# A change to a kernel

A Trainium2 kernel in Tile. Each change is traced through the code before it is run; then its result is given, and at the end why.

## The inputs

From the reference program:

~~~python
D_MODEL = 1024
BATCH = 1
SEQ = 2048
DEPTH = 1
CHUNK = 64
A_HEADS = 4
A_HEAD_DIM = 64
A_WIDTH = A_HEADS * A_HEAD_DIM
SGU_BLOCK = 128
B_WIDTH = 256
CONV_WIDTH = 31
C_HEADS = 8
C_HEAD_DIM = 64
C_WIDTH = C_HEADS * C_HEAD_DIM
DECAY_LORA = 64
ICLR_LORA = 64
MIX_WIDTH = A_WIDTH + B_WIDTH + C_WIDTH
PLE_DIM = 256
C_SHIFT_COLS = 3 * C_WIDTH + DECAY_LORA + ICLR_LORA
IN_COLS = 3 * A_WIDTH + 3 * B_WIDTH + C_SHIFT_COLS + C_WIDTH
RMS_EPS = 1e-6
LN_EPS = 1e-5
GN_EPS = 64e-5
DECAY_SCALE = math.exp(-0.5)
kernel_name = "hybrid_sgu_conformer_rwkv7_stream"
_drawn_inputs = setup_inputs
def setup_inputs(seed: int = 0) -> dict:
    key = jax.random.key(seed)
    ks = jax.random.split(key, 40)
    f32 = jnp.float32
    def nrm(k, shape, scale):
        return jax.random.normal(k, shape, f32) * scale
    def gain(k, shape):
        return 1.0 + 0.05 * jax.random.normal(k, shape, f32)
    L = DEPTH
    return {
        'x': nrm(ks[0], (BATCH, SEQ, D_MODEL), 1.0),
        'p': nrm(ks[1], (DEPTH, BATCH, SEQ, PLE_DIM), 1.0),
        'pre_norm_g': gain(ks[2], (L, D_MODEL)),
        'w_in': nrm(ks[3], (L, D_MODEL, IN_COLS), D_MODEL ** -0.5),
        'sgu_ln_g': gain(ks[4], (L, A_WIDTH)),
        'sgu_ln_b': nrm(ks[5], (L, A_WIDTH), 0.01),
        'sgu_w': nrm(ks[6], (L, A_HEADS, SGU_BLOCK, SGU_BLOCK), SGU_BLOCK ** -0.5),
        'sgu_b': 1.0 + nrm(ks[7], (L, A_HEADS, SGU_BLOCK), 0.1),
        'conv_w': nrm(ks[8], (L, CONV_WIDTH, B_WIDTH), CONV_WIDTH ** -0.5),
        'conv_b': nrm(ks[9], (L, B_WIDTH), 0.01),
        'conv_ln_g': gain(ks[10], (L, B_WIDTH)),
        'conv_ln_b': nrm(ks[11], (L, B_WIDTH), 0.01),
        'pw_w': nrm(ks[12], (L, B_WIDTH, B_WIDTH), B_WIDTH ** -0.5),
        'pw_b': nrm(ks[13], (L, B_WIDTH), 0.01),
        'shift_mu': jax.random.uniform(ks[14], (L, C_SHIFT_COLS), f32),
        'w0': nrm(ks[15], (L, C_WIDTH), 0.5),
        'w_up': nrm(ks[16], (L, DECAY_LORA, C_WIDTH), 0.5 * DECAY_LORA ** -0.5),
        'a0': nrm(ks[17], (L, C_WIDTH), 0.5),
        'a_up': nrm(ks[18], (L, ICLR_LORA, C_WIDTH), 0.5 * ICLR_LORA ** -0.5),
        'k_k': 0.85 + nrm(ks[19], (L, C_WIDTH), 0.05),
        'k_a': gain(ks[20], (L, C_WIDTH)),
        'r_k': nrm(ks[21], (L, C_HEADS, C_HEAD_DIM), 0.1),
        'lnx_g': gain(ks[22], (L, C_WIDTH)),
        'lnx_b': nrm(ks[23], (L, C_WIDTH), 0.01),
        'w_out': nrm(ks[24], (L, MIX_WIDTH, D_MODEL), MIX_WIDTH ** -0.5),
        'post_norm_g': gain(ks[25], (L, D_MODEL)),
        'ple_w': nrm(ks[26], (L, PLE_DIM, D_MODEL), PLE_DIM ** -0.5),
        'ple_gate_w': nrm(ks[27], (L, D_MODEL, D_MODEL), D_MODEL ** -0.5),
        'ple_gate_b': nrm(ks[28], (L, D_MODEL), 0.01),
    }
def setup_inputs(seed=0):
    import zlib
    import numpy as np
    out = dict(_drawn_inputs(seed))
    spreads = {}
    factors = {'sgu_ln_g': 4.287,
     'sgu_ln_b': 46.773,
     'conv_b': 8.0,
     'conv_ln_g': 4.609,
     'conv_ln_b': 59.558,
     'pw_b': 40.9,
     'k_k': 64.0,
     'lnx_b': 30.131,
     'ple_gate_b': 43.271,
     'sgu_b': 4.385,
     'w_up': 4.712,
     'k_a': 5.031,
     'lnx_g': 6.005}
    for name, (base, spread) in spreads.items():
        noise = np.random.default_rng([zlib.crc32(name.encode()), seed]).standard_normal(out[name].shape)
        drawn = base * np.exp(spread * noise) if base else spread * noise
        out[name] = __import__('jax').numpy.asarray(drawn.astype(out[name].dtype))
    for name, factor in factors.items():
        out[name] = (out[name] * factor).astype(out[name].dtype)
    return out
~~~

## The kernel

This version passes the check below. Parts that the changes do not touch are left out, as marked.

~~~python
import heapq
import math
from collections import defaultdict, deque
from contextlib import ExitStack
import concourse.bass as bass
import concourse.tile as tile
from concourse import mybir
from concourse.masks import make_identity
from concourse._compat import with_exitstack
F32 = mybir.dt.float32
F32R = mybir.dt.float32r
AF = mybir.ActivationFunctionType
ALU = mybir.AluOpType
AX = mybir.AxisListType
T = 2048
D = 1024
HT = 1024
DECAY = math.exp(-0.5)
RMS_EPS = 1e-6
LN_EPS = 1e-5
GN_EPS = 64e-5
V_PRE, V_MU, V_W0, V_A0, V_KK, V_KA, V_RK, V_LG, V_LB = 0, 8, 21, 25, 29, 33, 37, 41, 45
V_CB, V_CG, V_CBB, V_PB, V_SG, V_CW = 49, 51, 53, 55, 57, 59
V_N = 59 + 62
BUFS = {"L": 11, "mk": 7, "inv": 5, "w": 6, "jk": 1, "pg": 1, "yc": 2, "yn": 1, "h": 2}
@with_exitstack
def hybrid_kernel(ctx, tc, x, w_in, vecs, wup, pw_w, sgu_wt, sgu_lnb, sgu_b,
                  w_out, post_g, p_t, ple_w, gate_w, gate_b, out):
    nc = tc.nc
    sb = ctx.enter_context(tc.tile_pool(name="sb", bufs=1))
    psp = ctx.enter_context(tc.tile_pool(name="ps", bufs=1, space=bass.MemoryType.PSUM))
    dr = ctx.enter_context(tc.tile_pool(name="dr", bufs=1, space=bass.MemoryType.DRAM))
    ab_s = dr.tile([4, 128, T], F32, name="ab_s")
    ar_s = dr.tile([32, 128, 4, 128], F32, name="ar_s")
    bk_s = dr.tile([32, 128, 4, 2, 64], F32, name="bk_s")
    v_s = dr.tile([T, 2, 4, 64], F32, name="v_s")
    bo_s = dr.tile([4, 128, T], F32, name="bo_s")
    sg_s = dr.tile([4, 128, T], F32, name="sg_s")
    mx_s = dr.tile([T, D], F32, name="mx_s")
    uid = [0]
    def nm(s):
        uid[0] += 1
        return f"{s}{uid[0]}"
    def new(tag, shape=(128, 1024), dt=F32):
        return sb.tile(list(shape), dt, tag=tag, bufs=BUFS[tag], name=nm(tag))
    def at(v):
        tc.cur_priority = int(v * 1000)
    def run(streams):
        heap = []
        for i, g in enumerate(streams):
            heapq.heappush(heap, (next(g), i, g))
        while heap:
            t, i, g = heapq.heappop(heap)
            at(t)
            try:
                heapq.heappush(heap, (next(g), i, g))
            except StopIteration:
                pass
    def zps():
        return psp.tile([128, 1024], F32, tag="z", bufs=2, name=nm("z"))
    def mps(shape=(128, 512), tag="m"):
        return psp.tile(list(shape), F32, tag=tag, bufs=2, name=nm(tag))
    ident = sb.tile([128, 128], F32, name="ident")
    make_identity(nc, ident)
    ones64 = sb.tile([128, 128], F32R, name="ones64")
    onesm = sb.tile([128, 128], F32R, name="onesm")
    mask = sb.tile([128, 128], F32, name="mask")
# ... lines 68 to 73 left out
    for lo in (0, 64):
# ... lines 75 to 83 left out
    tinit = sb.tile([128, 16, 32], F32, name="tinit")
    pick = new("inv", (128, 16, 32))
    nc.gpsimd.memset(tinit, 0.0)
    for dup in range(2):
# ... lines 88 to 93 left out
        else:
            sel = sb.tile([128, 1], F32, name="sel")
# ... lines 96 to 108 left out
    vc = sb.tile([128, V_N], F32, name="vc")
    nc.scalar.copy(vc, vps)
    om = sb.tile([128, 17], F32, name="om")
# ... lines 112 to 115 left out
    def col(i):
        return vc[:, i:i + 1]
    epsr = sb.tile([128, 3], F32, name="epsr")
# ... lines 119 to 121 left out
    warm = sb.tile([128, 1], F32, name="warm")
    nc.scalar.activation(warm, epsr[:, 0:1], AF.Sqrt)
    one1 = sb.tile([1, 64], F32, name="one1")
# ... lines 125 to 149 left out
    zl = sb.tile([128, 13], F32, name="zl")
    halo = sb.tile([128, 2, 30], F32, name="halo")
    nc.gpsimd.memset(halo, 0.0)
    pc = sb.tile([128, 32, 4], F32, name="pc")
    def rstd(dst, src, scale, eps_col, n):
        nc.scalar.activation(dst, src, AF.Sqrt, scale=scale, bias=epsr[:, eps_col:eps_col + 1])
        nc.vector.reciprocal(dst, dst)
    def norm_h(g):
        ssq = sb.tile([128, 4], F32, tag="ssq", bufs=2, name=nm("ssq"))
# ... lines 159 to 165 left out
        rs = sb.tile([128, 4], F32, tag="rs", bufs=2, name=nm("rs"))
# ... lines 167 to 170 left out
    def parts(src):
        hl = [new("mk", dt=F32R) for _ in range(2)]
        nc.scalar.copy(hl[0], src)
        nc.gpsimd.tensor_tensor(out=hl[1], in0=src, in1=hl[0], op=ALU.subtract)
        return hl
    def sums(ps, ones, hls, sl):
        n = 0
        for hl in hls:
            for t in hl:
                nc.tensor.matmul(ps, lhsT=ones, rhs=t[:, sl], start=(n == 0), stop=(n == 2 * len(hls) - 1))
                n += 1
    def recip(t):
        for g in range(4):
            nc.vector.reciprocal(t[:, g * 256:(g + 1) * 256], t[:, g * 256:(g + 1) * 256])
    def build_h(xt):
        h = new("h", (128, 2, 8, 512), F32R)
        for k in range(8):
            tp = mps()
            for i in range(4):
                nc.tensor.transpose(tp[:, i * 128:(i + 1) * 128], xt[i][:, k * 128:(k + 1) * 128], ident)
            nc.scalar.activation(h[:, 0, k, :], tp, AF.Identity, scale=col(V_PRE + k))
            nc.vector.scalar_tensor_tensor(out=h[:, 1, k, :], in0=tp, scalar=col(V_PRE + k),
                                           in1=h[:, 0, k, :], op0=ALU.mult, op1=ALU.subtract)
        return h
    def load_w(ct):
        wr = new("w")
        nc.sync.dma_start(out=wr, in_=w_in[ct])
        ws = [new("w", dt=F32R) for _ in range(2)]
        nc.scalar.copy(ws[0], wr)
        nc.gpsimd.tensor_tensor(out=ws[1], in0=wr, in1=ws[0], op=ALU.subtract)
        return ws
    def gemm1(z, ws, h, g):
        n = 0
        for k in range(8):
            for a, b in ((0, 0), (0, 1), (1, 0)):
                nc.tensor.matmul(z[:, g * 512:(g + 1) * 512], lhsT=ws[a][:, k * 128:(k + 1) * 128],
                                 rhs=h[:, b, k, :], start=(n == 0), stop=(n == 23))
                n += 1
                yield 0.216
    def gemm(z, ws, h, g):
        for _ in gemm1(z, ws, h, g):
            pass
    def shift(j, half, z, tag="L"):
        o = new(tag)
        nc.scalar.activation(o, z, AF.Identity, scale=om[:, j:j + 1])
        nc.vector.scalar_tensor_tensor(out=o[:, 1:], in0=z[:, :HT - 1], scalar=col(V_MU + j), in1=o[:, 1:],
                                       op0=ALU.mult, op1=ALU.add)
        if half == 1:
            nc.vector.scalar_tensor_tensor(out=o[:, 0:1], in0=zl[:, j:j + 1], scalar=col(V_MU + j),
                                           in1=o[:, 0:1], op0=ALU.mult, op1=ALU.add)
        else:
            nc.scalar.copy(zl[:, j:j + 1], z[:, HT - 1:HT])
        return o
    def ch(t):
        return t.rearrange("p (c s) -> p c s", s=64)
    ORDER = [2, 3, 8, 6, 9, 7, 24]
# ... lines 227 to 230 left out
    NG = len(ORDER)
    NT = 6
    TG = {ct: i for i, ct in enumerate(ORDER)}
    W, Z, H, X = {}, {}, {}, {}
    def s_weights():
        for half in range(2):
            for n, ct in enumerate(ORDER):
                if half == 0 or n < NG - NT + 2:
                    yield half * NG + (n - 2.5 if half or n > 1 else n * 0.1 - 0.95)
                    W[half, ct] = load_w(ct)
    def s_x():
        for half in range(2):
            for g in range(2):
                yield half * (NG - 3.5) + 0.1 * g - 1
                X[2 * half + g] = norm_h(2 * half + g)
# ... lines 246 to 265 left out
    def s_lora(half, st):
        b0 = half * NG
        yield b0 + TG[24] + 0.1
        zz = Z[half, 24]
        at(b0 + TG[24] - 5)
        o = shift(12, half, zz, "mk")
        wa = new("pg")
        nc.scalar.activation(wa[0:64, :], o[0:64, :], AF.Tanh)
        nc.vector.tensor_copy(out=wa[64:128, :], in_=o[64:128, :])
        st["wa"] = wa
# ... lines 276 to 296 left out
    def s_prep(half, p, st):
# ... lines 298 to 304 left out
        for g in range(2):
# ... lines 306 to 311 left out
            nc.tensor.matmul(lp, lhsT=wup_t[64:128, p * 128:(p + 1) * 128],
                             rhs=wa[64:128, g * 512:(g + 1) * 512], start=True, stop=True)
            nc.scalar.activation(ic[:, g * 512:(g + 1) * 512], lp, AF.Sigmoid, bias=col(V_A0 + p))
        ep = new("L", (128, 16, 65))
        nc.vector.tensor_tensor_scan(ep.rearrange("p c s -> p (c s)"), rst.rearrange("p c s -> p (c s)"),
                                     sw.rearrange("p c s -> p (c s)"), 0.0, ALU.mult, ALU.add)
        em = new("L")
        nc.scalar.activation(ch(em), ep[:, :, 1:65], AF.Exp, scale=DECAY)
        nc.scalar.activation(ep, ep, AF.Exp, scale=-DECAY)
        nc.scalar.copy(pc[:, 16 * half:16 * half + 16, p], ep[:, :, 64])
        yield b0 + TG[12 + p] + 0.1
        at(b0 + TG[12 + p] - 5)
# ... lines 324 to 331 left out
        for g in range(2):
            sp = mps()
            sums(sp, ones64, [hl], slice(g * 512, (g + 1) * 512))
            nc.vector.tensor_scalar(out=rn[:, g * 512:(g + 1) * 512], in0=sp, scalar1=1e-12, scalar2=None,
                                    op0=ALU.max)
        nc.scalar.activation(rn, rn, AF.Sqrt)
# ... lines 338 to 344 left out
        for g in range(2):
            ar = new("L", (128, 8, 128))
            c8 = slice(8 * g, 8 * g + 8)
            nc.vector.scalar_tensor_tensor(out=ar[:, :, 0:64], in0=ch(rn)[:, c8], scalar=-1.0,
                                           in1=ep[:, c8, 0:64], op0=ALU.mult, op1=ALU.mult)
            nc.vector.tensor_tensor(out=ar[:, :, 64:128], in0=ch(rs_)[:, c8], in1=ep[:, c8, 1:65], op=ALU.mult)
            c0 = 16 * half + 8 * g
            nc.sync.dma_start(out=ar_s[c0:c0 + 8, :, p, :].rearrange("c p s -> p c s"), in_=ar)
        nc.gpsimd.tensor_tensor(out=rn, in0=rn, in1=ic, op=ALU.mult)
        nc.scalar.activation(ic, ic, AF.Identity, scale=col(V_KA + p), bias=om[:, 13 + p:14 + p])
# ... lines 355 to 358 left out
        for par in range(2):
            lo = 64 * par
            dst = bk_s[16 * half:16 * half + 16, lo:lo + 64, p, :, :].rearrange("c p k s -> p k c s")
            nc.sync.dma_start(out=dst[:, par], in_=ch(rn)[lo:lo + 64])
            nc.sync.dma_start(out=dst[:, 1 - par], in_=ch(em)[lo:lo + 64])
        vt = new("L")
        for g in range(2):
            tp = mps()
            for i in range(4):
                nc.tensor.transpose(tp[:, i * 128:(i + 1) * 128],
                                    vs_[:, g * 512 + i * 128:g * 512 + (i + 1) * 128], ident)
            nc.scalar.copy(vt[:, g * 512:(g + 1) * 512], tp)
        for par in range(2):
            nc.sync.dma_start(
                out=v_s[t0:t0 + HT, par, p, :].rearrange("(i t) d -> t i d", t=128),
                in_=vt.rearrange("t (i e d) -> t i e d", e=2, d=64)[:, :, par, :])
# ... lines 375 to 378 left out
        for g in range(2):
            sp = mps()
            sl = slice(g * 512, (g + 1) * 512)
            sums(sp, ones64, [hl], sl)
            nc.vector.tensor_tensor(out=vs_[:, sl], in0=sp, in1=vs_[:, sl], op=ALU.mult)
        nc.sync.dma_start(out=bo_s[p, :, t0:t0 + HT], in_=vs_)
    def silu_c(half, p):
        sg = new("pg")
        nc.scalar.activation(sg, Z[half, 25 + p], AF.Silu)
        nc.sync.dma_start(out=sg_s[p, :, half * HT:half * HT + HT], in_=sg)
    def s_silu(half):
        for p in range(4):
            b = half * NG + TG[25 + p]
            yield b + 0.1
            at(b - 5)
            silu_c(half, p)
    def s_sgu(half, st):
# ... lines 396 to 398 left out
        for ct in range(2):
            yield b0 + TG[2 + ct] + 0.1
            at(b0 + TG[2 + ct] - 5)
            o = new("mk")
            nc.scalar.copy(o, Z[half, 2 + ct])
            va.append(o)
        yield b0 + TG[3] + 0.5
        vn = [new("mk", (128, 4, 256)) for _ in range(2)]
        mv = sb.tile([128, 8, 2], F32, tag="mv", bufs=2, name=nm("mv"))
        for b2 in range(4):
            tp = mps((128, 2, 256))
            for i in range(2):
                for ct in range(2):
                    b = 2 * b2 + i
                    nc.tensor.transpose(tp[:, i, ct * 128:(ct + 1) * 128], va[ct][:, b * 128:(b + 1) * 128], ident)
            rs2 = sb.tile([128, 2], F32, tag="rs2", bufs=2, name=nm("rs2"))
            for i in range(2):
                bst = sb.tile([128, 6], F32, tag="st", bufs=4, name=nm("st"))
# ... lines 417 to 423 left out
        for ct in range(2):
            yield b0 + TG[4 + ct] + 0.1
            at(b0 + TG[4 + ct] - 5)
            ga = new("mk")
            nc.scalar.activation(ga, Z[half, 4 + ct], AF.Silu)
            yield b0 + TG[ct] + 0.1
            at(b0 + TG[ct] - 5)
            nc.vector.tensor_tensor(out=ga, in0=Z[half, ct], in1=ga, op=ALU.mult)
            yield b0 + TG[ct] + 0.5
            oa = new("mk")
            for g in range(2):
                mp = mps((128, 4, 128))
                for b in range(4):
                    for e in range(2):
                        hd = 2 * ct + e
                        nc.tensor.matmul(mp[64 * e:64 * e + 64, b, :],
                                         lhsT=vn[g][:, b, hd * 64:hd * 64 + 64], rhs=swt[:, hd, :],
                                         start=True, stop=True)
                og = oa.rearrange("p (g b t) -> p g b t", g=2, t=128)[:, g]
                nc.vector.scalar_tensor_tensor(out=og, in0=mp, scalar=col(V_SG + ct),
                                               in1=cmat[:, ct, :].unsqueeze(1).to_broadcast([128, 4, 128]),
                                               op0=ALU.mult, op1=ALU.add)
            nc.vector.tensor_tensor(out=oa, in0=oa, in1=ga, op=ALU.mult)
            nc.sync.dma_start(out=ab_s[ct, :, t0:t0 + HT], in_=oa)
    def s_pw(half, st):
        b0 = half * NG
# ... lines 450 to 453 left out
        for g in range(2):
            sl = slice(g * 512, (g + 1) * 512)
            mp = mps()
            sums(mp, onesm, hls, sl)
            for ct in range(2):
# ... lines 459 to 461 left out
        for ct in range(2):
            sq = new("mk")
            nc.scalar.activation(sq, cv[ct], AF.Square)
            hls.append(parts(sq))
        rb = new("mk")
        for g in range(2):
            sl = slice(g * 512, (g + 1) * 512)
            vp = mps()
            sums(vp, onesm, hls, sl)
            nc.scalar.activation(rb[:, sl], vp, AF.Sqrt, bias=epsr[:, 1:2])
# ... lines 472 to 483 left out
    def pw_in(half, ct, st):
        st["gb", ct] = gb = new("pg")
        nc.scalar.activation(gb, Z[half, 10 + ct], AF.Silu)
    def pw_out(half, ct, st):
        gb = st["gb", ct]
        for g in range(2):
            sl = slice(g * 512, (g + 1) * 512)
            pp = mps()
            for k in range(2):
                nc.tensor.matmul(pp, lhsT=pw_t[:, k, ct * 128:(ct + 1) * 128], rhs=st["cv", k][:, sl],
                                 start=(k == 0), stop=(k == 1))
                yield 0.86
            nc.vector.scalar_tensor_tensor(out=gb[:, sl], in0=pp, scalar=col(V_PB + ct), in1=gb[:, sl],
                                           op0=ALU.add, op1=ALU.mult)
        nc.sync.dma_start(out=ab_s[2 + ct, :, half * HT:half * HT + HT], in_=gb)
    S = []
    S += [s_weights(), s_x(), s_gemm(), s_silu(0), s_const()]
# ... lines 501 to 505 left out
    def split(dst_hi, dst_lo, src):
        nc.scalar.copy(dst_hi, src)
        nc.vector.tensor_tensor(out=dst_lo, in0=src, in1=dst_hi, op=ALU.subtract)
    run(S)
    P2 = 2 * NG - NT
    wo = []
    def load_wo(k):
        if k % 4 == 0:
            wo.append(new("h", (128, 2, 4, 1024), F32R))
        wr = new("w")
        nc.sync.dma_start(out=wr, in_=w_out[k * 128:(k + 1) * 128, :])
        nc.scalar.copy(wo[-1][:, 0, k % 4, :], wr)
        nc.gpsimd.tensor_tensor(out=wo[-1][:, 1, k % 4, :], in0=wr, in1=wo[-1][:, 0, k % 4, :], op=ALU.subtract)
    def tail():
        cts = ORDER[NG - NT:]
        for n, ct in enumerate(cts[:-2]):
            z = Z[1, ct] = zps()
            for g in range(2):
                yield from gemm1(z, W[1, ct], H[2 + g], g)
            if ct < 12:
                pw_in(1, ct - 10, st)
                yield from pw_out(1, ct - 10, st)
            else:
                silu_c(1, ct - 25)
            if n + 2 < NT:
                W[1, cts[n + 2]] = load_w(cts[n + 2])
        for ct in cts[-2:]:
            Z[1, ct] = zps()
        for g in range(2):
            for ct in cts[-2:]:
                yield from gemm1(Z[1, ct], W[1, ct], H[2 + g], g)
                if g == 1:
                    silu_c(1, ct - 25)
            for k in range(4):
                load_wo(4 * g + k)
        pg.append(new("pg"))
        nc.sync.dma_start(out=pg[0], in_=post_g.partition_broadcast(128))
    fq = deque()
    now = [0]
# ... lines 545 to 558 left out
    def fill(budget):
        at(P2 + 0.4 * now[0])
        mix(forced.pop(now[0], []), budget)
        now[0] += 1
    def pad(t):
        f = now[0]
        while fq and t > 0 and fq[0][0] <= f:
            try:
                c = next(fq[0][1])
                t -= c
                yield c
            except StopIteration:
                fq.popleft()
    def wait(t):
        yield from pad(t)
    def hot():
        at(P2 + 0.4 * now[0] - 8)
    def load_chunk(u, s, i):
        if i == 0:
            u.update({"ar": [], "bt": [], "bk": [], "uv": [], "mk": []})
        c = 4 * s + i
        arbt = new("L", (128, 2, 4, 128))
        nc.sync.dma_start(out=arbt[:, 0], in_=ar_s[c])
        if i % 2 == 0:
            u["bk2"] = new("L", (128, 2, 4, 128))
        bk = u["bk2"][:, i % 2]
        nc.sync.dma_start(out=bk, in_=bk_s[c].rearrange("p q k s -> p q (k s)"))
        u["ar"].append(arbt[:, 0])
        u["bt"].append(arbt[:, 1])
        u["bk"].append(bk)
    def load_v(u, s, j):
        c = 4 * s + 2 * j
        uv2 = new("L", (128, 2, 2, 256))
        for par in range(2):
            lo = 64 * par
            nc.gpsimd.memset(uv2[lo:lo + 64, :, par, :], 0.0)
            lo = 64 - lo
            for k in range(2):
                nc.sync.dma_start(out=uv2[lo:lo + 64, k, par, :],
                                  in_=v_s[(c + k) * 64:(c + k + 1) * 64, par].rearrange("t q d -> t (q d)"))
        u["uv"] += [uv2[:, 0], uv2[:, 1]]
    def scores(u, i):
        if i == 0:
            u["e1"] = new("inv", (128, 2, 16, 32))
        gd = u["e1"][:, 0]
        ar, bk, bt = u["ar"][i], u["bk"][i], u["bt"][i]
        mk = new("mk", (128, 2, 4, 128))
        u["mk"].append(mk)
        sp = [mps((128, 4, 128)) for _ in range(2)]
        for par in range(2):
            lo = 64 * par
            for p in range(4):
                nc.tensor.matmul(sp[par][:, p, :], lhsT=bk[lo:lo + 64, p, :], rhs=ar[lo:lo + 64, p, :],
                                 start=True, stop=True)
                yield 0.27
        for par in range(2):
            nc.vector.tensor_tensor(out=mk[:, par], in0=sp[par],
                                    in1=mask.unsqueeze(1).to_broadcast([128, 4, 128]), op=ALU.mult)
        for q in range(4):
            par, s0 = q // 2, 32 * (q % 2)
            nc.scalar.copy(gd[32 * q:32 * q + 32, 4 * i:4 * i + 4, :], mk[32 * q:32 * q + 32, par, :, s0:s0 + 32])
        tp = mps((128, 4, 128))
        for p in range(4):
            nc.tensor.transpose(tp[:, p, :], bk[:, p, :], ident)
            yield 0.22
        nc.scalar.copy(bt, tp)
    def inverse(u):
        gd, tmp2 = u["e1"][:, 0], u["e1"][:, 1]
        ml = new("inv", (128, 32, 32))
        nc.vector.transpose(out=ml.rearrange("l t s -> l (t s)"),
                            in_=gd.rearrange("p c t -> p t c").unsqueeze(2).to_broadcast([128, 32, 2, 16]))
        tl = gd
        nc.vector.tensor_copy(out=tl, in_=tinit)
        u["tt"] = tt = new("inv", (128, 16, 64))
        for q in (1, 3):
            nc.gpsimd.memset(tt[32 * q:32 * q + 32, :, 0:32], 0.0)
        for m in range(31, 0, -1):
            j0 = m // 2
            nj = 16 - j0
            tmp = tmp2
            nc.vector.tensor_tensor(out=tmp[:, :nj, :m], in0=tl[:, j0:, m:m + 1].to_broadcast([128, nj, m]),
                                    in1=ml[:, m, :m].unsqueeze(1).to_broadcast([128, nj, m]), op=ALU.mult)
            nc.vector.tensor_tensor(out=tl[:, j0:, :m], in0=tl[:, j0:, :m], in1=tmp[:, :nj, :m], op=ALU.add)
        tdn = new("inv", (128, 2, 16, 32))
        u["td"], u["tn"] = td, tn = tdn[:, 0], tdn[:, 1]
        nc.vector.transpose(out=td.rearrange("p c (j d) -> p j d c", d=2), in_=tl.rearrange("l j s -> l (j s)"))
        nc.vector.transpose(out=tn.rearrange("p c t -> p (c t)"), in_=td.rearrange("p c t -> p (c t)"))
        for q in range(4):
            s0 = 32 * (q % 2)
            nc.scalar.copy(tt[32 * q:32 * q + 32, :, s0:s0 + 32], td[32 * q:32 * q + 32])
    def below1(u):
        zp = mps((128, 16, 32))
        for cp in range(16):
            for par in range(2):
                lo = 64 * par
                nc.tensor.matmul(zp[lo + 32:lo + 64, cp, :], lhsT=u["mk"][cp // 4][lo:lo + 32, par, cp % 4, 32:64],
                                 rhs=u["tn"][lo:lo + 32, cp, :], start=True, stop=True, tile_position=(lo, lo + 32))
        u["zs"] = zs = u["e1"][:, 1]
        for par in range(2):
            lo = 64 * par + 32
            nc.scalar.copy(zs[lo:lo + 32], zp[lo:lo + 32])
        yield 1.1
    def below2(u):
        zs, td, tt = u["zs"], u["td"], u["tt"]
        tp = mps((128, 16, 32))
        for cp in range(16):
            for par in range(2):
                lo = 64 * par
                nc.tensor.matmul(tp[lo:lo + 32, cp, :], lhsT=zs[lo + 32:lo + 64, cp, :],
                                 rhs=td[lo + 32:lo + 64, cp, :], start=True, stop=True, tile_position=(lo + 32, lo))
        for par in range(2):
            lo = 64 * par
            nc.scalar.copy(tt[lo:lo + 32, :, 32:64], tp[lo:lo + 32])
        yield 1.1
    def chain(s, u, i, state, yc):
        c = 4 * s + i
        ar, uv, mk, bt = u["ar"][i], u["uv"][i], u["mk"][i], u["bt"][i]
        hot()
        ru = mps((128, 2, 256), tag="c")
        rp, up = ru[:, 0], ru[:, 1]
        for p in range(4):
            for par in range(2):
                lo = 64 * par
                o = rp[lo:lo + 64, p * 64:(p + 1) * 64]
                nc.tensor.matmul(o, lhsT=mk[:, par, p, 0:64], rhs=uv[:, par, p * 64:(p + 1) * 64],
                                 start=True, stop=False)
                nc.tensor.matmul(o, lhsT=ar[lo:lo + 64, p, 0:64], rhs=state[lo:lo + 64, p * 64:(p + 1) * 64],
                                 start=False, stop=True)
        rc = sb.tile([128, 256], F32, tag="rc", bufs=2, name=nm("rc"))
        nc.vector.tensor_copy(out=rc, in_=rp)
        fill(BUD)
        hot()
        tt = u["tt"]
        for p in range(4):
            for par in range(2):
                lo = 64 * par
                nc.tensor.matmul(up[lo:lo + 64, p * 64:(p + 1) * 64], lhsT=tt[lo:lo + 64, 4 * i + p, :],
                                 rhs=rc[lo:lo + 64, p * 64:(p + 1) * 64], start=True, stop=True)
        nc.vector.tensor_copy(out=uv[0:64, 0, :], in_=up[0:64, :])
        nc.scalar.copy(uv[64:128, 1, :], up[64:128, :])
        fill(BUD)
        hot()
        sy = mps((128, 2, 4, 64), tag="c")
        sp, yp = sy[:, 0].rearrange("p q d -> p (q d)"), sy[:, 1]
        for p in range(4):
            for par in range(2):
                lo = 64 * par
                nc.tensor.matmul(sp[lo:lo + 64, p * 64:(p + 1) * 64], lhsT=bt[:, p, lo:lo + 64],
                                 rhs=uv[:, par, p * 64:(p + 1) * 64], start=True, stop=True)
        st2 = sb.tile([128, 256], F32, tag="st2", bufs=3, name=nm("st2"))
        nc.vector.tensor_tensor(out=st2, in0=sp, in1=state, op=ALU.add)
        nc.vector.tensor_tensor(out=st2.rearrange("p (q d) -> p q d", d=64),
                                in0=st2.rearrange("p (q d) -> p q d", d=64),
                                in1=pc[:, c, :].unsqueeze(2).to_broadcast([128, 4, 64]), op=ALU.mult)
        fill(BUD)
        hot()
        for p in range(4):
            for par in range(2):
                lo = 64 * par
                o = yp[lo:lo + 64, p, :]
                nc.tensor.matmul(o, lhsT=state[lo:lo + 64, p * 64:(p + 1) * 64], rhs=ar[lo:lo + 64, p, 64:128],
                                 start=True, stop=False)
                nc.tensor.matmul(o, lhsT=uv[:, par, p * 64:(p + 1) * 64], rhs=mk[:, par, p, 64:128],
                                 start=False, stop=True)
        nc.scalar.copy(yc[:, :, 64 * (i % 2):64 * (i % 2) + 64], yp)
        return st2
    F = {}
    def norm1(t, yc):
        yn = new("yn", (128, 512))
        yk = mps()
        for p in range(4):
            nc.tensor.transpose(yk[:, p * 128:(p + 1) * 128], yc[:, p, :], ident)
        yield 0.43
        yv = yk.rearrange("t (h d) -> t h d", d=64)
        gmv = sb.tile([128, 8, 2], F32, tag="gmv", bufs=2, name=nm("gmv"))
        for h in range(8):
            st = sb.tile([128, 6], F32, tag="st", bufs=4, name=nm("st"))
            nc.vector.bn_stats(out=st, in_=yv[:, h, :])
            nc.vector.bn_aggr(out=gmv[:, h, :], in_=st)
        grs = sb.tile([128, 8], F32, tag="grs", bufs=2, name=nm("grs"))
        rstd(grs, gmv[:, :, 1], 1.0, 2, 8)
        yh = yn.rearrange("t (h d) -> t h d", d=64)
        nc.vector.tensor_tensor(out=yh, in0=yv, in1=gmv[:, :, 0:1].to_broadcast([128, 8, 64]), op=ALU.subtract)
        nc.gpsimd.tensor_tensor(out=yh, in0=yh, in1=grs.unsqueeze(2).to_broadcast([128, 8, 64]), op=ALU.mult)
        tsl = slice(t * 128, (t + 1) * 128)
        bs = new("w", (128, 2, 4, 128))
        nc.sync.dma_start(out=bs[:, 0], in_=bo_s[:, :, tsl].rearrange("q p t -> p q t"))
        nc.sync.dma_start(out=bs[:, 1], in_=sg_s[:, :, tsl].rearrange("q p t -> p q t"))
        oc = new("w", (128, 8, 128))
        nc.sync.dma_start(out=oc[:, 0:4, :], in_=ab_s[:, :, tsl].rearrange("q p t -> p q t"))
        F[t] = (yn, bs, oc)
    def norm2(t):
        yn, bs, oc = F[t]
        yt = mps((128, 4, 128))
        for p in range(4):
            nc.tensor.transpose(yt[:, p, :], yn[:, p * 128:(p + 1) * 128], ident)
        yield 0.43
        for p in range(4):
            nc.scalar.activation(oc[:, 4 + p, :], yt[:, p, :], AF.Identity, scale=col(V_LG + p),
                                 bias=col(V_LB + p))
        nc.gpsimd.tensor_tensor(out=oc[:, 4:8, :], in0=oc[:, 4:8, :], in1=bs[:, 0], op=ALU.add)
        nc.gpsimd.tensor_tensor(out=oc[:, 4:8, :], in0=oc[:, 4:8, :], in1=bs[:, 1], op=ALU.mult)
        oT = [new("w", (128, 8, 128), F32R) for _ in range(2)]
        nc.scalar.copy(oT[0], oc)
        nc.gpsimd.tensor_tensor(out=oT[1], in0=oc, in1=oT[0], op=ALU.subtract)
        F[t] = oT
    def outgemm(t):
# ... lines 766 to 768 left out
        for k in range(8):
            for nh in range(2):
                for n, (a, b) in enumerate(((0, 0), (0, 1), (1, 0))):
                    nc.tensor.matmul(mx[:, nh * 512:(nh + 1) * 512], lhsT=oT[a][:, k, :],
                                     rhs=wo[k // 4][:, b, k % 4, nh * 512:(nh + 1) * 512],
                                     start=(k == 0 and n == 0), stop=(k == 7 and n == 2))
                    yield 0.216
        jk = new("jk")
        sq = sb.tile([128, 1], F32, tag="sq1", bufs=2, name=nm("sq"))
        nc.scalar.activation(jk, mx, AF.Square, accum_out=sq)
        rstd(sq, sq, 1.0 / D, 0, 1)
        nc.vector.scalar_tensor_tensor(out=jk, in0=mx, scalar=sq, in1=pg[0], op0=ALU.mult, op1=ALU.mult)
        nc.sync.dma_start(out=mx_s[tsl, :], in_=jk)
    gw, gbt = {}, []
    def load_gate(k):
        if k == 10:
            gbb = new("L")
            nc.sync.dma_start(out=gbb, in_=gate_b.partition_broadcast(128))
            gbt.append(gbb)
            return
        if k == 4:
            gw["h"] = new("h", (128, 2, 4, 1024), F32R)
        if 4 <= k < 8:
            hl = [gw["h"][:, j, k - 4, :] for j in range(2)]
        else:
            hl = [new("mk" if k == 8 or k == 9 and j == 0 else "L", dt=F32R) for j in range(2)]
        wr = new("w")
        src = gate_w[k * 128:(k + 1) * 128, :] if k < 8 else ple_w[(k - 8) * 128:(k - 7) * 128, :]
        nc.sync.dma_start(out=wr, in_=src)
        split(hl[0], hl[1], wr)
        gw[k] = hl
    G = {}
    def gate_in(i):
        tsl = slice(i * 128, (i + 1) * 128)
        x2 = new("inv")
        nc.sync.dma_start(out=x2, in_=mx_s[tsl, :])
        xi = new("inv")
        nc.sync.dma_start(out=xi, in_=x[tsl, :])
        nc.vector.tensor_tensor(out=x2, in0=x2, in1=xi, op=ALU.add)
        pt = new("yn", (128, 2, 128))
        nc.sync.dma_start(out=pt, in_=p_t.rearrange("(k p) t -> p k t", p=128)[:, :, tsl])
        pT = new("yc", (128, 2, 2, 128), F32R)
        split(pT[:, 0], pT[:, 1], pt)
        xT = [new("w", (128, 8, 128), F32R) for _ in range(2)]
        G[i] = (x2, pT, xT)
    def gate_tr(i):
        x2, pT, xT = G[i]
        for b in range(2):
            tp = mps((128, 4, 128))
            for k in range(4):
                nc.tensor.transpose(tp[:, k, :], x2[:, (4 * b + k) * 128:(4 * b + k + 1) * 128], ident)
            nc.scalar.copy(xT[0][:, 4 * b:4 * b + 4, :], tp)
            nc.vector.tensor_tensor(out=xT[1][:, 4 * b:4 * b + 4, :], in0=tp,
                                    in1=xT[0][:, 4 * b:4 * b + 4, :], op=ALU.subtract)
    def gate_mm(i):
# ... lines 824 to 827 left out
        ot = new("inv")
        blocks = (range(4), range(4, 8)) if i == 0 else (range(8),)
        pps = []
        def pp_mm(nh):
            pp = mps(tag="c")
            pps.append(pp)
            n = 0
            for k in range(2):
                for a, b in ((0, 0), (0, 1), (1, 0)):
                    nc.tensor.matmul(pp, lhsT=pT[:, a, k, :], rhs=gw[8 + k][b][:, nh * 512:(nh + 1) * 512],
                                     start=(n == 0), stop=(n == 5))
                    n += 1
                    yield 0.216
        for ks in blocks:
            last = ks[-1] == 7
            for nh in range(2):
# ... lines 844 to 846 left out
                for k in ks:
                    for n, (a, b) in enumerate(((0, 0), (0, 1), (1, 0))):
                        nc.tensor.matmul(gz[:, sl], lhsT=xT[a][:, k, :], rhs=gw[k][b][:, sl],
                                         start=(k == 0 and n == 0), stop=(k == 7 and n == 2))
                        yield 0.216
                if not last:
                    continue
                nc.vector.tensor_tensor(out=ot[:, sl], in0=gz[:, sl], in1=gbb[:, sl], op=ALU.add)
                nc.scalar.activation(ot[:, sl], ot[:, sl], AF.Sigmoid)
                nc.vector.tensor_tensor(out=ot[:, sl], in0=pps[nh], in1=ot[:, sl], op=ALU.mult)
                nc.vector.tensor_tensor(out=ot[:, sl], in0=ot[:, sl], in1=x2[:, sl], op=ALU.add)
            if not last:
                yield None
        nc.sync.dma_start(out=out[tsl, :], in_=ot)
    NS = 8
    BUD = 1.8
    MIX = 0.7
    U = [{} for _ in range(NS + 1)]
    def call(fn, *a):
        def g():
            fn(*a)
            return
            yield
        return g()
    pg = []
    with tc.manual_schedule(engines={mybir.EngineType.PE}):
        at(P2)
        state = sb.tile([128, 256], F32, tag="st2", bufs=3, name="state0")
        nc.gpsimd.memset(state, 0.0)
        for i in range(4):
            load_chunk(U[0], 0, i)
        for j in range(2):
            load_v(U[0], 0, j)
        for i in range(2):
            load_chunk(U[1], 1, i)
        tl = tail()
        fq.append((0, tl))
        def go(t, *gens):
            at(P2)
            mix(gens, t)
        go(6)
        for i in range(4):
            go(1.0, scores(U[0], i))
        inverse(U[0])
        go(25)
        go(1.3, below1(U[0]))
        go(1.3, below2(U[0]))
        for i in range(2):
            go(1.3, scores(U[1], i))
        load_chunk(U[1], 1, 2)
        for s in range(NS):
# ... lines 898 to 909 left out
                forced[f + 12].append(call(load_v, un, s + 1, 1))
            if s + 2 < NS:
                un = U[s + 2]
                forced[f + 8].append(call(load_chunk, un, s + 2, 0))
                forced[f + 8].append(call(load_chunk, un, s + 2, 1))
                forced[f + 10].append(scores(un, 0))
                forced[f + 11].append(scores(un, 1))
                forced[f + 11].append(call(load_chunk, un, s + 2, 2))
            if s == NS - 1:
                for n, k in enumerate((8, 9, 10, 0, 1, 2, 3)):
                    forced[f + n].append(call(load_gate, k))
                forced[f + 9].append(call(gate_in, 0))
                forced[f + 10].append(call(gate_tr, 0))
            for i in range(4):
                if i % 2 == 0:
                    yc = new("yc", (128, 4, 128))
                state = chain(s, U[s], i, state, yc)
                if i % 2 == 1:
                    t = 2 * s + i // 2
                    f = now[0]
                    forced[f].append(norm1(t, yc))
                    forced[f + 2].append(norm2(t))
                    fq.append((f + 5, outgemm(t)))
            U[s].clear()
        P3 = P2 + 0.4 * now[0]
        gates = [gate_mm(0)]
        def upto(g):
            for c in g:
                if c is None:
                    return
        fill(BUD)
        while fq and fq[0][0] <= now[0] + 3:
# ... lines 942 to 950 left out
        for i in range(16):
            at(P3 + 1.4 * i)
            g = gates[0] if i == 0 else gate_mm(i)
            for n, _ in enumerate(g):
                if n == 2 and i < 15:
                    gate_in(i + 1)
                if n == (18 if i == 0 else 36) and i < 15:
                    gate_tr(i + 1)
_TC = dict(schedule_with_timeline_sim=True)
_NAMES = ["x", "w_in", "vecs", "wup", "pw_w", "sgu_wt", "sgu_lnb", "sgu_b",
          "w_out", "post_g", "p_t", "ple_w", "gate_w", "gate_b"]
def _layout(i):
    import numpy as np
    def c(a):
        return np.ascontiguousarray(a)
    def rows(a):
        return np.reshape(a, (-1, 128))
    vecs = np.concatenate(
        [rows(i[n]) for n in ("pre_norm_g", "shift_mu", "w0", "a0", "k_k", "k_a", "r_k", "lnx_g", "lnx_b",
                              "conv_b", "conv_ln_g", "conv_ln_b", "pw_b", "sgu_ln_g", "conv_w")], 0)
    return {
        "x": c(i["x"][0]),
        "w_in": c(i["w_in"][0].reshape(8, 128, 29, 128).transpose(2, 1, 0, 3).reshape(29, 128, 1024)),
# ... lines 974 to 986 left out
def kernel(**inputs):
# ... lines 988 to 990 left out
    laid = _layout({k: _np.asarray(v) for k, v in inputs.items()})
    nc = _bacc.Bacc("TRN2", target_bir_lowering=False, num_devices=1)
    arrays, args = {}, []
    for name in _NAMES:
        a = laid[name]
        arrays[f"in_{name}_dram"] = a
        args.append(nc.dram_tensor(f"in_{name}_dram", a.shape, mybir.dt.from_np(a.dtype), kind="ExternalInput").ap())
    args.append(nc.dram_tensor("out_0_dram", (T, D), F32, kind="ExternalOutput").ap())
    with tile.TileContext(nc, **_TC) as tc:
        hybrid_kernel(tc, *args)
    r = _run(nc, [arrays], core_ids=[0])
    return r.results[0]["out_0_dram"].reshape(1, T, D)
~~~

## The check

Each version is built for the chip and then run in the instruction-level simulator with its race detector on. The run must end, and the outputs must be finite and agree with the reference within bounds. A version can fail by a data race, a semaphore race, a deadlock, NaN or inf, wrong values, a read of memory that it has not written, or a refusal by the build. The simulator fills memory that was never written with NaN and refuses most reads of bytes that still belong to an earlier tile. Tile gives a tile its slot at its first write; tiles of one tag take their slots in the order in which the code first writes them, while other ready work may be reordered; a deadlock over slots is found when the kernel is built. The race detector takes semaphore waits and drains, with what follows from them, as order. Queue order serves between TensorE's matmuls and transposes, except in the row-tile case below; on another engine it does not order a compute instruction's write after an earlier compute instruction's read, whatever the distance. It also counts as data races, when nothing orders them, two engines on one PSUM bank and 32-partition quadrant, reads included; two matmuls from different row tiles of one tiling mode into one bank and quadrant; and two Pool instructions in which different Q7 cores both read or both write the same 16 partitions, the cores being counted from each operand's start partition. A wait on an engine's compute instruction covers its earlier compute instructions. Most reads of SBUF or PSUM bytes last written under another tensor's name are refused, padding included.

## Change 1, to the kernel above

~~~diff
--- before.py
+++ after.py
@@ -575,24 +575,23 @@
         at(P2 + 0.4 * now[0] - 8)
     def load_chunk(u, s, i):
         if i == 0:
-            u.update({"ar": [], "bt": [], "bk": [], "uv": [], "mk": []})
+            u.update({"am": [], "mk": [], "bt": [], "bk": [], "uv": []})
         c = 4 * s + i
-        arbt = new("L", (128, 2, 4, 128))
-        nc.sync.dma_start(out=arbt[:, 0], in_=ar_s[c])
+        am = new("L", (128, 2, 4, 128))
+        for par in range(2):
+            lo = 64 * par
+            nc.sync.dma_start(out=am[lo:lo + 64, par], in_=ar_s[c, lo:lo + 64])
         if i % 2 == 0:
             u["bk2"] = new("L", (128, 2, 4, 128))
         bk = u["bk2"][:, i % 2]
         nc.sync.dma_start(out=bk, in_=bk_s[c].rearrange("p q k s -> p q (k s)"))
-        u["ar"].append(arbt[:, 0])
-        u["bt"].append(arbt[:, 1])
+        u["am"].append(am)
         u["bk"].append(bk)
     def load_v(u, s, j):
         c = 4 * s + 2 * j
         uv2 = new("L", (128, 2, 2, 256))
         for par in range(2):
-            lo = 64 * par
-            nc.gpsimd.memset(uv2[lo:lo + 64, :, par, :], 0.0)
-            lo = 64 - lo
+            lo = 64 - 64 * par
             for k in range(2):
                 nc.sync.dma_start(out=uv2[lo:lo + 64, k, par, :],
                                   in_=v_s[(c + k) * 64:(c + k + 1) * 64, par].rearrange("t q d -> t (q d)"))
@@ -601,22 +600,27 @@
         if i == 0:
             u["e1"] = new("inv", (128, 2, 16, 32))
         gd = u["e1"][:, 0]
-        ar, bk, bt = u["ar"][i], u["bk"][i], u["bt"][i]
-        mk = new("mk", (128, 2, 4, 128))
+        am, bk = u["am"][i], u["bk"][i]
+        mb = new("mk", (128, 2, 4, 128))
+        mk, bt = mb[:, 0], mb[:, 1]
         u["mk"].append(mk)
+        u["bt"].append(bt)
         sp = [mps((128, 4, 128)) for _ in range(2)]
         for par in range(2):
             lo = 64 * par
             for p in range(4):
-                nc.tensor.matmul(sp[par][:, p, :], lhsT=bk[lo:lo + 64, p, :], rhs=ar[lo:lo + 64, p, :],
+                nc.tensor.matmul(sp[par][:, p, :], lhsT=bk[lo:lo + 64, p, :], rhs=am[lo:lo + 64, par, p, :],
                                  start=True, stop=True)
                 yield 0.27
         for par in range(2):
-            nc.vector.tensor_tensor(out=mk[:, par], in0=sp[par],
-                                    in1=mask.unsqueeze(1).to_broadcast([128, 4, 128]), op=ALU.mult)
+            lo, hi = 64 * par, 64 - 64 * par
+            nc.scalar.copy(mk[lo:lo + 64], sp[par][lo:lo + 64])
+            nc.vector.tensor_tensor(out=am[hi:hi + 64, par], in0=sp[par][hi:hi + 64],
+                                    in1=mask[hi:hi + 64].unsqueeze(1).to_broadcast([64, 4, 128]), op=ALU.mult)
+        nc.gpsimd.tensor_tensor(out=mk, in0=mk, in1=mask.unsqueeze(1).to_broadcast([128, 4, 128]), op=ALU.mult)
         for q in range(4):
-            par, s0 = q // 2, 32 * (q % 2)
-            nc.scalar.copy(gd[32 * q:32 * q + 32, 4 * i:4 * i + 4, :], mk[32 * q:32 * q + 32, par, :, s0:s0 + 32])
+            s0 = 32 * (q % 2)
+            nc.scalar.copy(gd[32 * q:32 * q + 32, 4 * i:4 * i + 4, :], mk[32 * q:32 * q + 32, :, s0:s0 + 32])
         tp = mps((128, 4, 128))
         for p in range(4):
             nc.tensor.transpose(tp[:, p, :], bk[:, p, :], ident)
@@ -651,7 +655,7 @@
         for cp in range(16):
             for par in range(2):
                 lo = 64 * par
-                nc.tensor.matmul(zp[lo + 32:lo + 64, cp, :], lhsT=u["mk"][cp // 4][lo:lo + 32, par, cp % 4, 32:64],
+                nc.tensor.matmul(zp[lo + 32:lo + 64, cp, :], lhsT=u["mk"][cp // 4][lo:lo + 32, cp % 4, 32:64],
                                  rhs=u["tn"][lo:lo + 32, cp, :], start=True, stop=True, tile_position=(lo, lo + 32))
         u["zs"] = zs = u["e1"][:, 1]
         for par in range(2):
@@ -672,23 +676,24 @@
         yield 1.1
     def chain(s, u, i, state, yc):
         c = 4 * s + i
-        ar, uv, mk, bt = u["ar"][i], u["uv"][i], u["mk"][i], u["bt"][i]
+        am, uv, mk, bt = u["am"][i], u["uv"][i], u["mk"][i], u["bt"][i]
         hot()
-        ru = mps((128, 2, 256), tag="c")
-        rp, up = ru[:, 0], ru[:, 1]
-        for p in range(4):
-            for par in range(2):
-                lo = 64 * par
-                o = rp[lo:lo + 64, p * 64:(p + 1) * 64]
-                nc.tensor.matmul(o, lhsT=mk[:, par, p, 0:64], rhs=uv[:, par, p * 64:(p + 1) * 64],
-                                 start=True, stop=False)
-                nc.tensor.matmul(o, lhsT=ar[lo:lo + 64, p, 0:64], rhs=state[lo:lo + 64, p * 64:(p + 1) * 64],
-                                 start=False, stop=True)
+        ry = mps((128, 2, 256), tag="c")
+        for par in range(2):
+            for p in range(4):
+                nc.tensor.matmul(ry[:, par, p * 64:(p + 1) * 64], lhsT=am[:, par, p, :],
+                                 rhs=uv[:, par, p * 64:(p + 1) * 64], start=True, stop=True)
         rc = sb.tile([128, 256], F32, tag="rc", bufs=2, name=nm("rc"))
-        nc.vector.tensor_copy(out=rc, in_=rp)
+        nc.vector.tensor_copy(out=rc[0:64], in_=ry[0:64, 0])
+        nc.scalar.copy(rc[64:128], ry[0:64, 1])
+        lo = 64 * (i % 2)
+        yr = yc[lo:lo + 64].rearrange("t (q e d) -> t e q d", e=2, d=64)
+        nc.scalar.copy(yr, ry[64:128].rearrange("t e (q d) -> t e q d", d=64))
         fill(BUD)
         hot()
         tt = u["tt"]
+        us = mps((128, 2, 256), tag="c")
+        up, sp = us[:, 0], us[:, 1]
         for p in range(4):
             for par in range(2):
                 lo = 64 * par
@@ -698,38 +703,37 @@
         nc.scalar.copy(uv[64:128, 1, :], up[64:128, :])
         fill(BUD)
         hot()
-        sy = mps((128, 2, 4, 64), tag="c")
-        sp, yp = sy[:, 0].rearrange("p q d -> p (q d)"), sy[:, 1]
-        for p in range(4):
+        y2 = mps((128, 2, 4, 64), tag="c")[64 * (i % 2):64 * (i % 2) + 64]
+        for par in range(2):
+            lo = 64 * par
+            for p in range(4):
+                nc.tensor.matmul(sp[lo:lo + 64, p * 64:(p + 1) * 64], lhsT=bt[:, p, lo:lo + 64],
+                                 rhs=uv[:, par, p * 64:(p + 1) * 64], start=True, stop=True)
+            for p in range(4):
+                nc.tensor.matmul(y2[:, par, p, :], lhsT=mk[lo:lo + 64, p, 64:128],
+                                 rhs=uv[lo:lo + 64, par, p * 64:(p + 1) * 64], start=True, stop=True)
+        if c < 31:
+            nx = U[s + (i + 1) // 4]["uv"][(i + 1) % 4]
+            st1 = sb.tile([128, 256], F32, tag="st1", bufs=1, name=nm("st1"))
+            nc.vector.tensor_tensor(out=st1, in0=sp, in1=state, op=ALU.add)
             for par in range(2):
                 lo = 64 * par
-                nc.tensor.matmul(sp[lo:lo + 64, p * 64:(p + 1) * 64], lhsT=bt[:, p, lo:lo + 64],
-                                 rhs=uv[:, par, p * 64:(p + 1) * 64], start=True, stop=True)
-        st2 = sb.tile([128, 256], F32, tag="st2", bufs=3, name=nm("st2"))
-        nc.vector.tensor_tensor(out=st2, in0=sp, in1=state, op=ALU.add)
-        nc.vector.tensor_tensor(out=st2.rearrange("p (q d) -> p q d", d=64),
-                                in0=st2.rearrange("p (q d) -> p q d", d=64),
-                                in1=pc[:, c, :].unsqueeze(2).to_broadcast([128, 4, 64]), op=ALU.mult)
+                (nc.vector if par == 0 else nc.gpsimd).tensor_tensor(
+                    out=nx[lo:lo + 64, par].rearrange("p (q d) -> p q d", d=64),
+                    in0=st1[lo:lo + 64].rearrange("p (q d) -> p q d", d=64),
+                    in1=pc[lo:lo + 64, c, :].unsqueeze(2).to_broadcast([64, 4, 64]), op=ALU.mult)
+            st2 = sb.tile([128, 256], F32, tag="st2", bufs=2, name=nm("st2"))
+            nc.vector.tensor_tensor(out=st2.rearrange("p (q d) -> p q d", d=64),
+                                    in0=st1.rearrange("p (q d) -> p q d", d=64),
+                                    in1=pc[:, c, :].unsqueeze(2).to_broadcast([128, 4, 64]), op=ALU.mult)
+            state = st2
+        nc.vector.tensor_tensor(out=yr, in0=y2, in1=yr, op=ALU.add)
         fill(BUD)
-        hot()
-        for p in range(4):
-            for par in range(2):
-                lo = 64 * par
-                o = yp[lo:lo + 64, p, :]
-                nc.tensor.matmul(o, lhsT=state[lo:lo + 64, p * 64:(p + 1) * 64], rhs=ar[lo:lo + 64, p, 64:128],
-                                 start=True, stop=False)
-                nc.tensor.matmul(o, lhsT=uv[:, par, p * 64:(p + 1) * 64], rhs=mk[:, par, p, 64:128],
-                                 start=False, stop=True)
-        nc.scalar.copy(yc[:, :, 64 * (i % 2):64 * (i % 2) + 64], yp)
-        return st2
+        return state
     F = {}
     def norm1(t, yc):
         yn = new("yn", (128, 512))
-        yk = mps()
-        for p in range(4):
-            nc.tensor.transpose(yk[:, p * 128:(p + 1) * 128], yc[:, p, :], ident)
-        yield 0.43
-        yv = yk.rearrange("t (h d) -> t h d", d=64)
+        yv = yc.rearrange("t (h d) -> t h d", d=64)
         gmv = sb.tile([128, 8, 2], F32, tag="gmv", bufs=2, name=nm("gmv"))
         for h in range(8):
             st = sb.tile([128, 6], F32, tag="st", bufs=4, name=nm("st"))
@@ -747,6 +751,7 @@
         oc = new("w", (128, 8, 128))
         nc.sync.dma_start(out=oc[:, 0:4, :], in_=ab_s[:, :, tsl].rearrange("q p t -> p q t"))
         F[t] = (yn, bs, oc)
+        return ()
     def norm2(t):
         yn, bs, oc = F[t]
         yt = mps((128, 4, 128))
@@ -871,12 +876,14 @@
     pg = []
     with tc.manual_schedule(engines={mybir.EngineType.PE}):
         at(P2)
-        state = sb.tile([128, 256], F32, tag="st2", bufs=3, name="state0")
+        state = sb.tile([128, 256], F32, tag="st2", bufs=2, name="state0")
         nc.gpsimd.memset(state, 0.0)
         for i in range(4):
             load_chunk(U[0], 0, i)
         for j in range(2):
             load_v(U[0], 0, j)
+        for par in range(2):
+            nc.gpsimd.memset(U[0]["uv"][0][64 * par:64 * par + 64, par], 0.0)
         for i in range(2):
             load_chunk(U[1], 1, i)
         tl = tail()
@@ -922,7 +929,7 @@
                 forced[f + 10].append(call(gate_tr, 0))
             for i in range(4):
                 if i % 2 == 0:
-                    yc = new("yc", (128, 4, 128))
+                    yc = new("yc", (128, 512))
                 state = chain(s, U[s], i, state, yc)
                 if i % 2 == 1:
                     t = 2 * s + i // 2
~~~

### Trace

1. The hunks, in order.
- `load_chunk`: `arbt` becomes `am` ("L"); two DMAs write `am[lo:lo + 64, par]`.
- `load_v`: the memset of `uv2[lo:lo + 64, :, par, :]` is removed.
- `scores`: `mb` ("mk") holds `mk` and `bt`; `sp[par]` is evacuated half by ScalarE, half by VectorE into `am`; GpSimd masks `mk`; the `gd` copies lose the `par` index.
- `below1`: the `mk` index loses `par`.
- `chain`, first part: `ry` (tag "c") takes K=128 matmuls; three evacuations go to `rc` and `yr`; `us` (tag "c") holds `up` and `sp`.
- `chain`, second part: new PSUM tile `y2` (tag "c"); `st1`; the state is written into the next chunk's `uv`; "st2" bufs 3 to 2; `yr += y2`.
- `norm1`: transposes and `yield` removed, `yc` read directly, `return ()`.
- Main block: `state0` bufs 2; memsets of the first `uv`; `yc` becomes (128, 512).

2. Partly left out: `mix`, `s_prep`, the mask construction and lines 898 to 909 (the loads for segment s+1). Nothing below is guessed from them.

3. Is `am` fully written before `chain` reads `am[:, par, p, :]`? For par=0 the DMA writes partitions 0:64 and `out=am[hi:hi + 64, par]` writes 64:128. For par=1 the DMA writes 64:128 and VectorE writes 0:64. The scores matmul reads only `am[lo:lo + 64, par, p, :]`, the DMA half. All four quarters have a writer under the name `am`.

4. Is `uv` fully written without the memset? The DMA fills `uv2[64:128, k, 0]` and `uv2[0:64, k, 1]`. The other halves come from the new memsets for c=0 and from `out=nx[lo:lo + 64, par]` in chain c-1 afterwards. Trips: c=0 gives `U[0]["uv"][1]`; c=3 gives `U[1]["uv"][0]`; c=30 gives `U[7]["uv"][3]`; c=31 skips. For i=3 the pair j=0 of segment s+1 has to be traced already; the printed line places j=1 at `f + 12`, and j=0 lies in the left-out lines. With three `fill` calls per chain, chain i=3 spans f+9 to f+11.

5. Arithmetic of `ry`. For par=0, rows 0:64 pair `ar` with the state and rows 64:128 pair masked scores with v. Output partitions 0:64 equal the old `rp`; partitions 64:128 are the transposed y without the u term. The u term is `y2`, from `mk[lo:lo + 64, p, 64:128]` against `uv[lo:lo + 64, par]` after u has replaced the state there. `yr` is "t e q d" on a "(q e d)" layout, so head = 2p + par, as after the old transposes. The sums agree.

6. The partition-shifted copies `rc[64:128] <- ry[0:64, 1]` and `yr <- ry[64:128]` are ScalarE copies with one PSUM input of 64 partitions, starting at 0 or 64. The Trainium skill does not state a rule on such a shift for ScalarE, so this stays open as a possible refusal. `out=yr, in0=y2, in1=yr` has one PSUM input and both inputs start at `64 * (i % 2)`. The GpSimd instructions touch `mk`, `mask`, `nx`, `st1`, `pc`, all SBUF, and the three operands of the par=1 multiply all start at 64.

7. Two engines on one bank. `ry` is 2 x 256 x 4 B = 2 KiB, one bank. VectorE reads `ry[0:64, 0]` and ScalarE reads `ry[0:64, 1]`: same bank, quadrants 0 and 1, reads against reads. Tile serialises a same-bank pair of two engines within one tensor, and both reads are of `ry`. The same covers the two evacuations of `sp[par]` and the TensorE writes of `sp` into `us` after the reads of `up`.

8. Tag "c" has 2 slots, and each chain now takes three tiles. c=0: `ry` in slot A, `us` in B, `y2` needs A. `ry` is released after its three copies, which depend only on the `ry` matmuls and on the "rc" and "yc" slots. c=1: `ry` needs B, freed after `st1` reads `sp`; `us` needs A, freed after `yr += y2`. No reader of a "c" tile waits on the later "c" tile that needs its slot, so no cycle arises here. "st2" with 2 slots: `st2` of chunk c+1 needs the slot of the state that `st1` of chunk c has read. "st1" with 1 slot frees after its three readers.

9. The `y2` matmuls. The tile is (128, 2, 4, 64) fp32, 2 KiB, one bank, sliced to partitions `64 * (i % 2)` to +64. For i=0: par=0 writes `y2[:, 0, p, :]` with `lhsT=mk[0:64, p, 64:128]`, `rhs=uv[0:64, 0, ...]`, K=64, row tile 0, column tile 0. par=1 writes `y2[:, 1, p, :]` with `lhsT=mk[64:128, ...]`, row tile 64, column tile 0. Both are 64 x 64 tiles, the same mode, and both land in quadrants 0 and 1 of the same bank. For i=1 and i=3 both land in quadrants 2 and 3. The Trainium skill, "PSUM — Partial Sum Buffer", states that different row tiles must not access one bank at the same time and that software has to synchronise them; disjoint columns do not help.

10. How does this differ from the row-tiled matmuls kept from before? `up[lo:lo + 64, ...]` has row tile lo writing partitions lo, so the two row tiles use different quadrants. The scores matmuls give each row tile its own tile `sp[par]`. `below1` and `below2` write different quadrants per `par`. `y2` is the first place where two row tiles of one mode share bank and quadrant.

11. Does anything order the two groups? TensorE order for i=0: four `sp` matmuls (par 0), four `y2` (row 0), four `sp` (par 1, K=128), four `y2` (row 64). The check accepts queue order between TensorE instructions except across row tiles, and Tile gives two TensorE instructions queue order only. The four K=128 matmuls in between carry no wait on TensorE. A chain through another engine would serve: the par=1 group waits on `nc.scalar.copy(uv[64:128, 1, :], up[64:128, :])`, and that copy waits on the `up` matmuls, which precede the par=0 `y2` group. The readers of the par=0 results, `st1` and `yr += y2`, read both `par` halves and come after both groups. No `fill` lies between them. Thus no semaphore path leads from the row-0 writes to the row-64 writes, and the pair is unordered from chunk c=0 onward.

12. `norm1` now has no `yield`. `forced[f].append(norm1(t, yc))` therefore runs the body at once and queues `()`. Its "yn" and "w" tiles are traced one `fill` earlier than before. Whether `mix` accepts a tuple depends on left-out lines; `next(())` would raise, iteration would not. The value looks chosen for iteration, but the printed lines do not decide it.

13. Slots and space. "L" still takes one tile per chunk plus `bk2` and `uv2`; "mk" one per chunk. `st1` adds 1 KiB and "st2" drops 1 KiB. The first write of `uv2` is now the DMA or the `nx` write, within the same lifetime. A slot deadlock from the earlier `norm1` cannot be derived from the printed lines.

14. Weighing. A build failure through `mix`, the shifted copies or slot order would come first, but none is shown by the printed code. The `y2` conflict of steps 9 to 11 is independent of schedule and occurs in the first chain. Values and initialisation close. The forecast is a data race: row tiles 0 and 64 writing one PSUM bank and quadrant pair of `y2`.

Verdict before the run: it fails with a data race (chance of passing: 10 in 100).

### Result

The version failed with a data race.

~~~text
PsumBankConflict: PSUM bank conflict (core 0): PE WRITE(c697_5355) and the earlier PE WRITE(c697_5355) both use PSUM bank 6, partitions 0-31, and nothing orders them: the earlier instruction is PE instruction #3303 and engine PE is only synchronized with PE instructions through #3281. PSUM collision: two Tensor Engine matmuls from different row tiles (stationary operands at SBUF partitions 0 and 64, tiling mode 64x64) write the same PSUM bank quadrant (partitions 0-63 and 0-63) without ordering. The PE array runs different row tiles of one tiling mode concurrently; on trn2 this is NRT error 1004 (PSUM_COLLISION) at 4 or more fp32 columns per matmul and silently wrong sums at 1-2 columns.
Prior Instruction I-5363 :  PE Matmult out=[dt.float32@c697_5355_set+192:[[512, 64], [1, 64]]] in=[dt.float32@L624_4719_set+192:[[1024, 64], [1, 64]], dt.float32@mk631_4770_set+448:[[1024, 64], [1, 64]]] start_tensor_calc=True stop_tensor_calc=True tile_size=(64, 64) tile_position=(0, 0) 
Current Instruction I-5368 :  PE Matmult out=[dt.float32@c697_5355_set+256:[[512, 64], [1, 64]]] in=[dt.float32@L624_4719_set+65792:[[1024, 64], [1, 64]], dt.float32@mk631_4770_set+65600:[[1024, 64], [1, 64]]] start_tensor_calc=True stop_tensor_calc=True tile_size=(64, 64) tile_position=(64, 0) 
~~~

## Trying a fix

Steps 9 to 11 found this fault. PE instructions I-5363 at tile_position=(0, 0) and I-5368 at (64, 0) are the par=0 and par=1 writes of `y2`, tile c697_5355 in bank 6. A repair must make the row-64 group wait for a reader of the row-0 results.

~~~diff
--- before.py
+++ after.py
@@ -713,4 +713,5 @@
                 nc.tensor.matmul(y2[:, par, p, :], lhsT=mk[lo:lo + 64, p, 64:128],
                                  rhs=uv[lo:lo + 64, par, p * 64:(p + 1) * 64], start=True, stop=True)
+            nc.vector.tensor_tensor(out=yr[:, par], in0=y2[:, par], in1=yr[:, par], op=ALU.add)
         if c < 31:
             nx = U[s + (i + 1) // 4]["uv"][(i + 1) % 4]
@@ -728,5 +729,4 @@
                                     in1=pc[:, c, :].unsqueeze(2).to_broadcast([128, 4, 64]), op=ALU.mult)
             state = st2
-        nc.vector.tensor_tensor(out=yr, in0=y2, in1=yr, op=ALU.add)
         fill(BUD)
         return state
~~~

The par=0 add waits for the row-0 matmuls. The row-64 matmuls then write the bank it read, so Tile makes them wait for VectorE, which orders the two groups. The two adds cover the same elements, and no PSUM slot is added. A later fault may have been hidden: the Pool multiply starting at partition 64 reads and writes through other Q7 cores than full-width Pool instructions. That risk and the unprinted `mix` weigh most. Chance of passing: 66 in 100.

The patched version passed the check.

The run confirms that a reader between the two `y2` groups orders them; the patched version was not run on a chip. This cures the fault: the row-64 matmuls now wait for the par=0 add, and that add waits for the row-0 matmuls. It gives up any overlap of the two row tiles. A reader between the groups is one repair and not, as the try has it, the only one: keeping the tile whole, without the slice to `64 * (i % 2)`, and writing `y2[lo:lo + 64, par, p, :]` would give each row tile its own quadrants, with the adds reading them there. The forecast's Pool risk did not show.

## Why change 1 failed

By the message and the Trainium skill, "PSUM — Partial Sum Buffer", two row tiles of one mode may not write one bank and quadrant without synchronisation. Before the change layout protected y: `o = yp[lo:lo + 64, p, :]` put each row tile in its own quadrants. By the skill a chip raises error 1004 when such writes overlap at 64 columns; whether the intervening `sp` matmuls keep them apart there is not run.

The trace in hindsight. The forecast was right, and steps 9 to 11 decided it. Steps 4, 12 and 13 rested partly on left-out lines (the j=0 `load_v`, `mix`, slot order) and said so. The run got past the build, and the patched version keeps `return ()`, the partition-shifted copies of step 6 and the same tags and bufs, so those doubts close for the build and the simulator; the shifted copies on a chip are not run.

To carry over. When a change adds matmuls in different row tiles of one tiling mode (here one group has its `lhsT` and `rhs` at partition 0, the other at 64), write down each output's bank and 32-partition quadrants; row tiles of one mode need different quadrants, different banks (as in different PSUM tiles), or a wait or an explicit drain between them, since separate columns and TensorE queue order do not keep them apart.
